# A change to a kernel

A Trainium2 kernel in raw Bass. Each change is traced through the code before it is run; then its result is given, and at the end why.

## The inputs

From the reference program:

~~~python
D_MODEL = 1024
BATCH = 1
SEQ = 256
DEPTH = 1
MEM_LEN = 256
EPS = 1e-6
LRU_WIDTH = 512
LRU_BLOCKS = 8
LRU_BLOCK = LRU_WIDTH // LRU_BLOCKS
CONV_WIDTH = 4
LRU_C = 8.0
MLA_HEADS = 8
QK_NOPE = 64
QK_ROPE = 32
QK_HEAD = QK_NOPE + QK_ROPE
V_DIM = 64
Q_LORA = 256
KV_LORA = 128
MLA_WIDTH = MLA_HEADS * V_DIM
ROPE_THETA = 10000.0
Q_BLOCK = 128
MIX_WIDTH = LRU_WIDTH + MLA_WIDTH
OFF_Y = LRU_WIDTH
OFF_CQ = 2 * LRU_WIDTH
OFF_CKV = OFF_CQ + Q_LORA
OFF_KR = OFF_CKV + KV_LORA
IN_COLS = OFF_KR + QK_ROPE
MEM_HEADS = 4
MEM_HEAD_DIM = 128
MEM_WIDTH = MEM_HEADS * MEM_HEAD_DIM
D_FF = 2816
FFN_CONV = 3
DEPTH_2 = 2
HEAD_DIM = 64
N_ATTN_HEADS = D_MODEL // HEAD_DIM
N_DIFF_HEADS = N_ATTN_HEADS // 4
DIL_GROUPS = ((128, 1), (512, 4), (2048, 16))
HEADS_PER_DIL = (N_ATTN_HEADS - N_DIFF_HEADS) // len(DIL_GROUPS)
N_DIL_HEADS = HEADS_PER_DIL * len(DIL_GROUPS)
DIL_WIDTH = N_DIL_HEADS * HEAD_DIM
DIFF_QK_DIM = HEAD_DIM // 2
DIFF_V_WIDTH = N_DIFF_HEADS * HEAD_DIM
def setup_inputs(seed=0):
    out = dict(first_inputs(seed))
    for name, value in second_inputs(seed + 1).items():
        if name != "x":
            out[name + "_2"] = value
    return out
def setup_inputs(seed=0):
    import zlib
    import numpy as np
    out = dict(_drawn_inputs(seed))
    spreads = {}
    factors = {'lru_b_a': 8.0,
     'lru_b_i': 8.0,
     'mem_attn_norm': 6.776,
     'mem_norm': 3.802,
     'mem_q_norm': 3.429,
     'mem_k_norm': 3.421,
     'ffn_conv_b': 3.707,
     'attn_norm_2': 2.848,
     'dil_q_gain_2': 8.0,
     'dil_k_gain_2': 8.0,
     'diff_q_gain_2': 8.0,
     'diff_k_gain_2': 5.434,
     'diff_lambda_q2_2': 6.539,
     'diff_lambda_k2_2': 2.824,
     'diff_out_gain_2': 24.886,
     'hgrn_norm_2': 33.785,
     'hgrn_out_gain_2': 109.476,
     'ffn_norm_2': 8.0,
     'moe_norm_2': 7.232}
    for name, (base, spread) in spreads.items():
        noise = np.random.default_rng([zlib.crc32(name.encode()), seed]).standard_normal(out[name].shape)
        drawn = base * np.exp(spread * noise) if base else spread * noise
        out[name] = __import__('jax').numpy.asarray(drawn.astype(out[name].dtype))
    for name, factor in factors.items():
        out[name] = (out[name] * factor).astype(out[name].dtype)
    return out
~~~

## The kernel

This version passes the check below. Parts that the changes do not touch are left out, as marked.

~~~python
import math
import numpy as np
import concourse.bass as bass
from concourse import mybir
F32 = mybir.dt.float32
I32 = mybir.dt.int32
U32 = mybir.dt.uint32
ALU = mybir.AluOpType
ACT = mybir.ActivationFunctionType
AX = mybir.AxisListType.X
P = 128
S = 256
WORK = 13312
TT = S // P
D = 1024
KD = D // P
EPS = 1e-6
HALF = 512
UNIT = 2048
RAW = 7
RING = RAW + 3
SPLIT = 3
LRU_W = 512
LC = LRU_W // P
Q_LORA, KV_LORA, ROPE = 256, 128, 32
HEADS, NOPE, QK, VD = 8, 64, 96, 64
TAIL = Q_LORA + KV_LORA + ROPE
D_FF = 2816
FT = D_FF // P
MEM_HEADS = 4
DIL_HEADS = 12
DIFF_HEADS = 4
HG_HEADS, CHUNK = 8, 64
NE, FE = 8, 3584
ECH = FE // HALF
E_UNITS = 6 * ECH
LAM_INIT = 0.8 - 0.6 * math.exp(-0.3 * 0)
FAR = 1.0e32
def offsets(sizes):
    at, out = 0, {}
    for name, n in sizes:
        out[name] = at
        at += n
    return out, at
CONST, N_CONST = offsets([("ident", P), ("ones", P), ("inv_freq", ROPE // 2), ("reset", S),
                          ("chunk_causal", P), ("tie", NE * NE), ("slot", P), ("before", P),
                          ("token", TT), ("out_row", 3 * TT), ("slot1", P), ("slot64", P), ("others", NE),
                          ("turn", NE), ("unit0", NE), ("cap", NE), ("dist", 4 * (P + S))])
COLS, N_COLS = offsets([("attn_norm", KD), ("mem_attn_norm", KD), ("mem_norm", KD), ("ffn_norm", KD),
                        ("attn_norm_2", KD), ("ffn_norm_2", KD), ("hgrn_norm_2", KD), ("moe_norm_2", KD),
                        ("q_a_norm", 2), ("kv_a_norm", 1), ("lru_out_norm", LC), ("mla_out_norm", LC),
                        ("mem_q_norm", 1), ("mem_k_norm", 1), ("lru_conv_w", 8 * LC), ("lru_conv_b", 2 * LC),
                        ("lru_b_a", 2 * LC), ("lru_b_i", 2 * LC), ("lru_lambda", 2 * LC),
                        ("ffn_conv_w", 3 * 2 * FT), ("ffn_conv_b", 2 * FT), ("hgrn_lb_logits_2", 2 * HG_HEADS),
                        ("moe_w_router_2", KD * NE), ("dil_q_gain_2", 1), ("dil_k_gain_2", 1), ("diff_q_gain_2", 1),
                        ("diff_k_gain_2", 1), ("mla_q_norm", 1), ("mla_k_norm", 1),
                        ("hgrn_out_gain_2", 1)])
ROWS, N_ROWS = offsets([("mla_q_norm", QK), ("mla_k_norm", QK), ("diff_lambda_q1_2", 32),
                        ("diff_lambda_k1_2", 32), ("diff_lambda_q2_2", 32), ("diff_lambda_k2_2", 32),
                        ("diff_out_gain_2", 64)])
F32R = mybir.dt.float32r
UNITS_AT, N_FIXED = offsets([("w_in_x", 2), ("w_in_tail", 2), ("w_in_y", 2), ("w_mem_kv", 4), ("w_uq", 1), ("w_ukv", 1), ("w_out", 4),
                             ("w_mem_q", 2), ("w_mem_o", 2), ("w_up", FT), ("w_down", FT // 2), ("attn_w_in", 12),
                             ("attn_w_out", 4), ("ffn_gate_up", FT), ("ffn_w_down", FT // 2), ("hgrn_w_in", 16),
                             ("hgrn_w_out", 4)])
N_UNITS = N_FIXED + NE * E_UNITS
FIRST_RAW = N_FIXED % RAW
assert E_UNITS % RAW == 0 and E_UNITS % SPLIT == 0
EXPERT_ORDER = []
for _c in range(ECH + 1):
    if _c < ECH:
        EXPERT_ORDER += [("gate", _c, 0), ("gate", _c, 1), ("up", _c, 0), ("up", _c, 1)]
    if _c > 0:
        EXPERT_ORDER += [("down", _c - 1, 0), ("down", _c - 1, 1)]
UNIT_OF = {u: j for j, u in enumerate(EXPERT_ORDER)}
NARROW_ORDER = []
for _c in range(ECH + 1):
    if _c < ECH:
        NARROW_ORDER += [("gate", _c, 0), ("up", _c, 0), ("gate", _c, 1), ("up", _c, 1)]
    if _c > 0:
        NARROW_ORDER += [("down", _c - 1, 0), ("down", _c - 1, 1)]
NARROW_OF = {u: j for j, u in enumerate(NARROW_ORDER)}
GROUPS = ((0, 1), (None, 2), (3, 4), (5, 6), (None, 7))
NG, NH = len(GROUPS), sum(_w is not None for _w, _ in GROUPS)
NARROW_IN_PAIRS = []
for _c in range(ECH + 1):
    if _c < ECH:
        NARROW_IN_PAIRS += [("gate", _c, 0), ("gate", _c, 1), ("up", _c, 0), ("up", _c, 1)]
    if _c > 0:
        NARROW_IN_PAIRS += [("down", _c - 1, 0), ("down", _c - 1, 1)]
AHEAD = 4
# ... lines 92 to 99 stand in the diff
    STREAM += [(_g, 1, ("down", ECH - 1, _h)) for _h in range(2)]
STREAM_AT = {_u: N_FIXED + _n for _n, _u in enumerate(STREAM)}
assert len(STREAM) == len(STREAM_AT) == NE * E_UNITS
M = 64
TURN = (0, 1, 2, 6, 3, 7, 4, 5)
OVER = 2 * NE
DIL_SLOPES = [2.0 ** (-8.0 * (h + 1) / 16) for h in range(16)]
NORMS = ["attn_norm", "mem_norm", "mem_attn_norm", "ffn_norm", "attn_norm_2", "ffn_norm_2", "hgrn_norm_2", "moe_norm_2"]
def build(nc, units_d, consts_d, cols_d, rows_d, lru_w_d, x_d, mem_d, pos_d, out_d):
    def sb(name, shape, dt=F32):
        return nc.alloc_sbuf_tensor(name, [P] + shape, dt)
    wh = sb("wh", [SPLIT, UNIT], F32R)
    wl = sb("wl", [SPLIT, UNIT], F32R)
    hT_at = nc.sbuf_base
    hT_both = sb("hT_both", [2, KD, S], F32R)
    hTh, hTl = hT_both[:, 0, :, :], hT_both[:, 1, :, :]
    work_at = nc.sbuf_base
    work_and_x = sb("work_and_x", [WORK + UNIT])
    work = work_and_x[:, 0:WORK]
    x = work_and_x[:, WORK:].rearrange("p (t d) -> p t d", t=TT)
    consts_at = nc.sbuf_base
    consts = sb("consts", [N_CONST])
    cols = sb("cols", [N_COLS])
    rows = sb("rows", [N_ROWS])
    pos = sb("pos", [TT], I32)
    junk = sb("junk", [HALF])
    small = sb("small", [416])
    sb("pad", [(-nc.sbuf_base % 128) // 4])
    raw = sb("raw", [RAW + 1, UNIT])
    xn = raw[:, RAW, :].rearrange("p (t d) -> p t d", t=TT)
    hTh_f, hTl_f = [nc.alloc_sbuf_tensor_at(f"hT_f{i}", [P, KD, S], F32, offset=hT_at + 4 * KD * S * i) for i in range(2)]
    work_r = nc.alloc_sbuf_tensor_at("work_r", [P, WORK], F32R, offset=work_at)
    work_b = nc.alloc_sbuf_tensor_at("work_b", [P, 2 * WORK], mybir.dt.bfloat16, offset=work_at)
    consts_r = nc.alloc_sbuf_tensor_at("consts_r", [P, N_CONST], F32R, offset=consts_at)
    ps = nc.alloc_psum_tensor("ps", [P, 8, HALF], F32)
    taken = [0]
    def tiny(n):
        taken[0] += n
        assert taken[0] <= 416
        return small[:, taken[0] - n:taken[0]]
    def area(at, *shape, of=None):
        n = int(np.prod(shape))
        assert at + n <= WORK
        v = (work if of is None else of)[:, at:at + n]
        if len(shape) == 2:
            v = v.rearrange("p (a b) -> p a b", a=shape[0])
        if len(shape) == 3:
            v = v.rearrange("p (a b c) -> p a b c", a=shape[0], b=shape[1])
        return v
    def routing_area(at, *shape):
        v = consts[:, CONST["dist"] + at:CONST["dist"] + at + int(np.prod(shape))]
        return v if len(shape) == 1 else v.rearrange("p (a b) -> p a b", a=shape[0])
    def const(name, n, at=0):
        return consts[:, CONST[name] + at:CONST[name] + at + n]
    def col(name, c, n=1):
        return cols[:, COLS[name] + c:COLS[name] + c + n]
    def row(name, n):
        return rows[:, ROWS[name]:ROWS[name] + n]
    ident = const("ident", P)
    ones = const("ones", P)
    sems = {}
    SHARED = {
        "oT_hi": dict(mla=4, mem=2, attn=4, hgrn=4), "hid_hi": dict(ffn=FT, ffn2=FT), "hid": dict(ffn=FT, ffn2=FT, narrow=0),
        "att_scores": (8, 4, 20), "att_max": (8, 4, 20), "att_probs": (16, 8, 20),
        "att_transposed": (8, 4, 16), "att_probsT": (8, 4, 16), "att_weighted": (8, 4, 16), "att_out": (8, 4, 16),
        "qkT_ps": dict(mla=8, mem=4, attn=8), "qkT": dict(mla=8, mem=4, attn=8),
        "oT_ps": dict(mla=2, mem=2, attn=4, hgrn=4, narrow=0), "oT": dict(mla=4, mem=2, attn=4, hgrn=4),
        "x_change": dict(mixer=10, memory=5, ffn=14, attn=7, ffn2=14, hgrn=7),
        "ms": dict(latent=1, mla_head=1, lru=1, mla_key=1, mem_k=1, mla=1, mem_q=2, attn_head=4, hgrn=2),
        "std": dict(latent=1, mla_head=1, lru=1, mla_key=1, mem_k=1, mla=1, mem_q=2, attn_head=4, hgrn=2),
        "gu": dict(ffn=FT, ffn2=FT, narrow=0), "in_copied": dict(lru=8, mem=6), "in_read": dict(attn=12, hgrn=14),
        "first": dict(ffn=FT, ffn2=FT, narrow=0), "summed": dict(ffn=FT, ffn2=FT), "gated": dict(lru=1, hgrn=2), "product": dict(lru=2, ffn=FT, ffn2=FT),
        "in": dict(lru=8, mem=8, attn=16, hgrn=24), "gated_sigmoid": dict(ffn=FT, ffn2=FT, narrow=0), "gated_read": dict(ffn=FT, ffn2=FT),
    }
    place = {}
    for shared, parts in SHARED.items():
        start = 0
        for stage, n in (parts.items() if isinstance(parts, dict) else zip(("mla", "mem", "dil"), parts)):
            place[stage + "_" + shared] = (shared, start)
            start += n
# ... lines 180 to 184 left out
    def reached(name, value):
        return sem(name), value + place.get(name, (name, 0))[1]
    def tile_of(name, i):
        return reached(name, 3 * (i // TT) + 2 + i % TT)
    raw_loaded = [sem(f"raw_loaded{i}") for i in range(RAW)] + [sem(name) for name in ("lru_w_loaded", "mem_loaded",)]
# ... lines 190 to 259 left out
    slot, slot1, slot64 = const("slot", P), const("slot1", P), const("slot64", P)
# ... lines 261 to 275 left out
    X_AFTER = {"mixer": 4, "memory": 8, "ffn": 12, "attn2": 16, "ffn2": 20, "hgrn": 24}
    NORM_NEEDS = {"mem_attn_norm": 4, "ffn_norm": 8, "attn_norm_2": 12, "ffn_norm_2": 16, "hgrn_norm_2": 20,
                  "moe_norm_2": 24}
    def rows_of(name):
        return {"mem_attn_norm": area(0, TT, D), "moe_norm_2": area(10240, TT, D)}.get(name, xn)
    def attention_heads(stage):
        if stage == "mla":
            return [dict(q=mqT[0:QK, h, :], k=mkT[0:QK, h, :], dv=VD, v=[mv[:, j, h * VD:(h + 1) * VD] for j in range(2)],
                         out=mo[:, :, h * VD:(h + 1) * VD]) for h in range(HEADS)]
        return [dict(q=eqT[:, h, :], k=ekT[:, h, :], dv=P, v=[ev[:, j, h * P:(h + 1) * P] for j in range(2)],
                     out=eo[:, :, h * P:(h + 1) * P]) for h in range(MEM_HEADS)]
    MEM_OT = (7, 0)
    ATT_HEADS = {s: attention_heads(s) for s in ("mla", "mem")}
    ATT_P = {"mla": (7000, 7512, 11264), "mem": (10240, 10752, 11264)}
    ATT_PT = {"mla": (9048, 9560), "mem": (11776, 12288)}
    heads_st = [sb(f"heads_st{i}", [64]) for i in range(3)]
    att = {s: dict(p=[area(at, HALF) for at in ATT_P[s]], pT=[area(at, HALF) for at in ATT_PT[s]],
                   nmax=tiny(2 * len(ATT_HEADS[s])), sum=tiny(2 * len(ATT_HEADS[s])), inv=tiny(2 * len(ATT_HEADS[s])))
           for s in ATT_HEADS}
    for s in ATT_HEADS:
        att[s]["scale"] = None
    dnmax, dsum, dinv = tiny(40), tiny(40), tiny(16)
    def score_of(i):
        if i < 8:
            b = 32 * (i % 4)
            return 0, slice(b, b + 32), i // 4, const("dist", DIST_W, 3 * DIST_W), DIL_SLOPES[DIL_HEADS + i // 2], 24 + 2 * i
        h = i - 8
        g, hh = h // 4, h % 4
        b = 64 * (hh % 2)
        return g + 1, slice(b, b + 64), hh // 2, const("dist", DIST_W, g * DIST_W), DIL_SLOPES[h], 2 * h
    def value_of(j):
        c = 64 * (j + DIL_HEADS if j < DIFF_HEADS else j - DIFF_HEADS)
        return j // 4, j % 4, slice(c, c + 64)
    def mem_scale(i):
        u = 32 + 4 * (i // 2)
        return heads_st[2][:, u:u + 4].rearrange("p (t h) -> p t h", t=TT)[:, :, i % 2]
    lam4 = tiny(8)
    warm = tiny(1)
    mla_gain = tiny(2)
    sp = {k: tiny(8) for k in ("a", "b", "c", "s", "s2", "p", "out")}
    lat = {k: tiny(4) for k in ("ssq", "ms", "std", "r")}
    k_ssq = tiny(TT)
    q_eps = tiny(TT)
    osq = {k: tiny(2) for k in ("ssq", "ms", "std", "r")}
    att["mla"]["scale"] = heads_st[2][:, 0:2 * HEADS].rearrange("p (t h) -> p t h", t=TT)
    turn_by = [[[junk[:, 256 + 32 * (4 * i + 2 * half + k):288 + 32 * (4 * i + 2 * half + k)].rearrange("p (t c) -> p t c", t=TT)
                 for k in range(2)] for half in range(2)] for i in range(2)]
    rope = {k: area(11096 + 32 * i, TT, ROPE // 2) for i, k in enumerate(("ang", "k", "r", "tmp"))}
    lbs = {k: tiny(8) for k in ("d", "lb", "one_minus")}
    dec = tiny(32)
    attn_ms, attn_std = junk[:, 128:208], junk[:, 208:288]
    rh, rl = sb("rh", [KD * NE], F32R), sb("rl", [KD * NE], F32R)
    alpha = sb("alpha", [2, 24])
    rt = junk[:, 328:408].rearrange("p (i t e) -> p i t e", i=5, t=TT)
    logitsT = work[0:NE, 12992:12992 + S]
    rcmp = [routing_area(HALF + 128 * i, TT * NE * NE) for i in range(2)]
    slots = routing_area(768, NE + OVER + 2, TT)
    places = routing_area(820, NE + OVER, TT)
    gates = routing_area(868, NE + OVER, TT)
    by_turn = routing_area(916, NE, NE)
    place_of, gate_of = routing_area(980, TT, NE), routing_area(996, TT, NE)
    load_of, turn_of, in_turn_of = routing_area(1012, NE), routing_area(1020, NE), routing_area(1028, NE)
    order = sb("order", [NE], I32)
    counted_slots = junk[:, 442:466].rearrange("p (i e) -> p i e", i=TT + 1)
    row_and_gate = junk[:, 466:474].rearrange("p (t c) -> p t c", t=TT)
    narrow_weights, narrow_rows = area(7680, TT, P), routing_area(1036, TT, 4)
    both_rows_and_gates = junk[:, 474:482]
    slot_row_and_gate = junk[:, 474:478]
    out_row = sb("out_row", [3], U32)
    narrow_row_and_gate = junk[:, 478:482]
    over = sb("over", [1], I32)
    xsel = rcmp[1][:, 0:TT * NE].rearrange("p (t e) -> p t e", t=TT)
    rtv = {k: tiny(2) for k in ("v1", "v2", "w1", "w2")}
    posf = tiny(2)
    counts = {}
    def narrow_after(g, c):
        return E_UNITS * g + (4 if c == 0 else 6 * c + 2)
    def group_of(g):
        wide, narrow = GROUPS[g]
        before = sum(w is not None for w, _ in GROUPS[:g])
# ... lines 356 to 363 stand in the diff
    FIRST_PAIR = N_FIXED + RAW + 1
# ... lines 365 to 382 stand in the diff
        ins.then_inc(sem(name), by)
    @block.tensor
    def _(pe):
        newest = [0]
        def unit(n):
            pe.wait_ge(sem("hi_made"), n + 1)
            newest[0] = n
            return wh[:, n % SPLIT, :], wl[:, n % SPLIT, :]
        def rest_made():
            pe.wait_ge(sem("lo_made"), newest[0] + 1)
        def release(n, name):
            released[n] = reached(name, counts[name])
        def split_product(out, terms, first=True, last=True, ready=None, weights="moving", rest=rest_made):
            for j, (sh, sl, mh, ml) in enumerate(terms):
                if ready is not None:
                    ready(j)
                nc.tensor.matmul(out, sh, mh, start=(first and j == 0), stop=False)
                if weights == "moving":
                    nc.tensor.matmul(out, sl, mh, start=False, stop=False)
                else:
                    nc.tensor.matmul(out, sh, ml, start=False, stop=False)
            rest()
            for j, (sh, sl, mh, ml) in enumerate(terms):
                done = last and j == len(terms) - 1
                if weights == "moving":
                    ins = nc.tensor.matmul(out, sh, ml, start=False, stop=done)
                else:
                    ins = nc.tensor.matmul(out, sl, mh, start=False, stop=done)
            return ins
        def by_k(w, k, n):
            return [p[:, 0:k * n].rearrange("p (k n) -> p k n", k=k) for p in w]
        def accumulate(out, pairs, first=True, last=True):
            for j, (l, r) in enumerate(pairs):
                ins = nc.tensor.matmul(out, l, r, start=(first and j == 0), stop=(last and j == len(pairs) - 1))
            return ins
        fresh = [0, 0]
        def keep_running(bank, times, n=S):
            for _ in range(times):
                nc.tensor.matmul(ps[:, bank, 0:n], ident, consts[:, 0:n], start=True, stop=True)
        def norm(name):
            i = NORM_OF[name]
            if name in SCALED_LATER:
                for t in range(TT):
                    for c in range(KD):
                        if c % 4 == 0:
                            pe.wait_ge(*reached("x_ready", NORM_NEEDS[name] - 3 + 2 * t + c // 4))
                        ins = nc.tensor.transpose(ps[:, NORM_BANK[name] + c // 2, (c % 2) * S + t * P:(c % 2) * S + (t + 1) * P],
                                                  x[:, t, c * P:(c + 1) * P], ident)
                        if t == TT - 1 and c % 2 == 1:
                            counted(ins, "norm_transposed")
                fresh[:] = [i, 0]
                return
            if name in BY_TILE:
                for t in range(TT):
                    if name == "hgrn_norm_2":
                        keep_running(0, 4 - 3 * t)
                    pe.wait_ge(*reached("norm_xn", TT * i + t + 1))
                    for c in range(KD):
                        ins = nc.tensor.transpose(ps[:, NORM_BANK[name] + c // 2, (c % 2) * S + t * P:(c % 2) * S + (t + 1) * P],
                                                  rows_of(name)[:, t, c * P:(c + 1) * P], ident)
                        if t == TT - 1 and c % 2 == 1:
                            counted(ins, "norm_transposed")
                fresh[:] = [i, 0]
                return
            pe.wait_ge(*reached("norm_xn", TT * (i + 1)))
            if i == 0:
                pe.wait_ge(*reached("params", 16 * 2))
            for g in range(4):
                for c2 in range(2):
                    for t in range(TT):
                        c = 2 * g + c2
                        ins = nc.tensor.transpose(ps[:, NORM_BANK[name] + g, c2 * S + t * P:c2 * S + (t + 1) * P],
                                                  rows_of(name)[:, t, c * P:(c + 1) * P], ident)
                counted(ins, "norm_transposed")
            fresh[:] = [i, 0]
        def tile_ready(k):
            i, done = fresh
            if k >= done:
                fresh[1] = 2 * (k // 2) + 2
                pe.wait_ge(*reached("norm_out", KD * i + fresh[1]))
# ... lines 463 to 1034 left out
        def hg_oT(half, b):
# ... lines 1036 to 1043 left out
            counted(ins, "hgrn_oT_ps")
# ... lines 1045 to 1169 left out
        def group(g):
# ... lines 1171 to 1204 left out
            def narrow_unit(what):
# ... lines 1206 to 1208 left out
                return raw_at(n).rearrange("p (k n) -> p k n", k=k)
# ... lines 1210 to 1325 left out
                for u, what in enumerate(("gate", "up")):
                    if u == 1 and c > 0:
                        transposed(of, c - 1)
                    for half in range(2):
                        if i == 0 and c == 0 and u == 0:
                            pe.wait_ge(sem("bank7_free"), bank7(2 + 2 * half))
                        w = unit_of((what, c, half))
                        ts = slice(i * P, (i + 1) * P)
                        ins = split_product(ps[:, b + u, :],
                                            [(hTh[:, 4 * half + k, ts], hTl[:, 4 * half + k, ts], w[0][:, k, :], w[1][:, k, :])
                                             for k in range(4)], first=(half == 0), last=(half == 1),
                                            rest=rest_of((what, c, half)))
                        ins.then_inc(sem("unit_used"), 1)
                if c == ECH - 1:
                    pe.wait_ge(sem("weighted"), every(1, 1))
                    pe.wait_ge(sem("bank7_free"), bank7(4 + i))
                    for t in range(TT):
                        ins = nc.tensor.matmul(ps[:, 7, 0:4], Gw[:, t, :], row_and_gate[:, t, :], start=(t == 0), stop=(t == TT - 1))
                    ins.then_inc(sem("bank7_full"), 1)
                if c > 0:
                    pe.wait_ge(sem("expert_hid"), of(ECH, c))
                    if c == 1:
                        pe.wait_ge(sem("y_scaled"), every(2, 2))
                    down(c - 1, 0)
                    if c == ECH - 1:
                        transposed(of, c)
                    down(c - 1, 1)
            if i == 1:
                pe.wait_ge(sem("chosen"), p + (NG + 2))
                pe.wait_ge(sem("bank7_free"), bank7(6))
                for q in range(4):
                    gather(q)
            pe.wait_ge(sem("expert_hid"), of(ECH, ECH))
            for half in range(2):
                down(ECH - 1, half)
        def transposed(of, c):
            pe.wait_ge(sem("hidden"), of(ECH, c + 3))
            if c > 0:
                pe.wait_ge(sem("expert_hid"), of(ECH, c))
            for f in range(4):
                ins = nc.tensor.transpose(ps[:, 6, f * P:(f + 1) * P], eh[c % 2][:, f * P:(f + 1) * P], ident)
            ins.then_inc(sem("hidden_transposed"), 1)
        pe.wait_ge(sem("chosen"), 1)
        for q in range(4):
            if q % 2 == 0:
                pe.wait_ge(sem("tokens_left"), q // 2 + 1)
            gather(q)
        for g in range(NG):
            group(g)
        pe.wait_ge(sem("routed"), 1)
        with nc.tensor.If(nc.tensor.value_load(over[0:1, 0:1], min_val=0, max_val=1)):
            pe.wait_ge(sem("chosen"), NG + 1)
            pe.wait_ge(sem("bank7_free"), NG * 6)
            pe.wait_ge(sem("y_scaled"), 2 * NE + 2)
            for q in range(4):
                gather(q)
            over_experts()
    @block.sync
    def _(sp_):
        sp_.dma_start(cols[:], cols_d).then_inc(sem("cols_loaded"), 16)
        for t in range(TT):
            sp_.dma_start(x[:, t, :], x_d[:, t, :]).then_inc(sem(f"x{t}_loaded"), 16)
        early = CONST["reset"]
        sp_.dma_start(consts[:, 0:early], consts_d[:, 0:early]).then_inc(sem("params"), 16)
        sp_.dma_start(pos[:], pos_d).then_inc(sem("params"), 16)
        def load(n, slot_n, source):
            sp_.dma_start(raw_slot(slot_n), source).then_inc(raw_loaded[slot_n % RAW], 16)
        head = RAW + FIRST_RAW
        for n in range(head):
            if n >= RAW:
                sp_.wait_ge(sem("lo_made"), n - RAW + 1)
            load(n, n, units_d[n])
            if n == 2:
                sp_.dma_start(consts[:, early:CONST["dist"]], consts_d[:, early:CONST["dist"]]).then_inc(sem("consts_loaded"), 16)
            if n == 3:
                sp_.dma_start(lru_w[:], lru_w_d).then_inc(sem("lru_w_loaded"), 16)
            if n == RAW - 1:
                sp_.wait_ge(*reached("norm_transposed", 4))
                sp_.dma_start(mem[:], mem_d).then_inc(sem("mem_loaded"), 16)
                sp_.dma_start(rows[:], rows_d.partition_broadcast(P)).then_inc(sem("rows_loaded"), 16)
# ... lines 1406 to 1412 stand in the diff
                load(None, head + j, units_d[g * RAW + (head + j)])
        for n in range(N_FIXED, N_FIXED + RAW):
            sp_.wait_ge(sem("lo_made"), n - RAW + 1)
            load(None, n, of_pair(n // 2, n % 2))
        def freed(n):
            g, narrow, what = STREAM[n - N_FIXED]
            if narrow:
# ... lines 1420 to 1431 stand in the diff
                for overwritten in (n - RING, n - RING + 1):
                    freed(overwritten)
            else:
                sp_.wait_ge(sem("out_written"), 16 * TT)
                sp_.wait_ge(sem("tokens_left"), 2)
            sp_.dma_start(raw_pair(n), pairs_d[at[GROUPS[g][narrow]] + UNIT_OF[what] // 2]).then_inc(raw_loaded[signal_of(n)], 16)
        def again(n, before, source):
            sp_.wait_ge(sem("lo_made"), before)
            load(None, n, source)
        sp_.wait_ge(sem("routed"), 1)
        with nc.sync.If(nc.sync.value_load(over[0:1, 0:1], min_val=0, max_val=1)):
            sp_.wait_ge(*reached("narrow_gu", NG * E_UNITS))
            made_before = N_FIXED + NH * E_UNITS
            twice = 2 * RAW
            groups = NE * E_UNITS // twice
            for j in range(twice):
                if j < RAW:
                    load(None, N_UNITS + j, of_pair((N_FIXED + j) // 2, j % 2))
                else:
                    again(N_UNITS + j, made_before + j - RAW + 1, of_pair((N_FIXED + j) // 2, j % 2))
            with nc.sync.Fori(1, groups) as g:
                for j in range(twice):
                    again(N_UNITS + j, g * twice + (made_before + j - RAW + 1),
                          of_pair(g * RAW + (N_FIXED + j) // 2, j % 2))
            with nc.sync.Fori(0, groups) as g:
                for j in range(twice):
                    again(N_UNITS + j, g * twice + (made_before + NE * E_UNITS + j - RAW + 1),
                          of_pair(g * RAW + (N_FIXED + j) // 2, j % 2))
            for j in range(SPLIT):
                again(N_UNITS + j, made_before + OVER * E_UNITS + j - RAW + 1, of_pair((N_FIXED + j) // 2, j % 2))
    @block.scalar
    def _(act):
        A = nc.scalar.activation
        made = [0]
        def hi_to(m):
            for n in range(made[0], m):
                act.wait_ge(raw_loaded[n % RAW], 16 * (n // RAW + 1))
                if n >= SPLIT:
                    act.wait_ge(*released[n - SPLIT])
                A(wh[:, n % SPLIT, :], raw_slot(n), ACT.Copy).then_inc(sem("hi_made"), 1)
            made[0] = max(made[0], m)
        def norm_stats(name, tiles=range(TT), last=True):
            i = NORM_OF[name]
            src = mem if name == "mem_norm" else x
            if 0 in tiles:
                if name == "attn_norm":
                    pass
                elif name == "mem_norm":
                    act.wait_ge(*reached("mem_loaded", 16))
                elif name not in SCALED_LATER:
                    A(warm, ones[:, 0:1], ACT.Sqrt)
            for t in tiles:
                if name == "attn_norm":
                    act.wait_ge(*reached(f"x{t}_loaded", 16))
                if name in NORM_NEEDS:
                    act.wait_ge(*reached("x_ready", NORM_NEEDS[name] - (2 if t == 0 else 0)))
                squares = mem_squares if name == "mem_norm" else rows_of(name)
                A(squares[:, t, :], src[:, t, :], ACT.Square, accum_out=ssq[:, 2 * i + t:2 * i + t + 1]).then_inc(sem("norm_ssq"), 1)
                if name in BY_TILE:
                    act.wait_ge(*reached("norm_ms", TT * i + t + 1))
                    A(std[:, 2 * i + t:2 * i + t + 1], msum[:, 2 * i + t:2 * i + t + 1], ACT.Sqrt).then_inc(sem("norm_std"), 1)
            if name in BY_TILE or not last:
                return
            if name == "mem_norm":
                A(warm, ones[:, 0:1], ACT.Sqrt)
            act.wait_ge(*reached("norm_ms", TT * (i + 1)))
            A(std[:, 2 * i:2 * i + 2], msum[:, 2 * i:2 * i + 2], ACT.Sqrt).then_inc(sem("norm_std"), TT)
            if i == 0:
                hi_to(1)
                act.wait_ge(*reached("cols_loaded", 16))
        def norm_high(name, ahead):
            i = NORM_OF[name]
            for c in range(KD):
                act.wait_ge(*reached("norm_transposed", 4 * i + c // 2 + 1))
                A(hTh[:, c, :], ps[:, NORM_BANK[name] + c // 2, (c % 2) * S:(c % 2 + 1) * S], ACT.Identity,
                  scale=col(name, c)).then_inc(sem("norm_hi"), 1)
            hi_to(ahead)
        def norm(name, ahead):
            if name in SCALED_LATER:
                A(warm, ones[:, 0:1], ACT.Sqrt)
                norm_high(name, 0)
                norm_stats(name)
                hi_to(ahead)
# ... lines 1515 to 1523 left out
        def attention(stage, between={}):
            heads, a = ATT_HEADS[stage], att[stage]
            n = len(heads)
            for i in range(n + 1):
                if i < n:
# ... lines 1529 to 1531 left out
                    for t in range(TT):
                        A(a["p"][i % 3][:, t * S:(t + 1) * S], ps[:, i % 2, t * S:(t + 1) * S], ACT.Exp,
                          bias=a["nmax"][:, 2 * i + t:2 * i + t + 1], scale=(a["scale"][:, t, i:i + 1] if a["scale"] is not None else 1.0),
# ... lines 1535 to 1754 left out
        at = UNITS_AT["attn_w_in"]
# ... lines 1756 to 1897 left out
        at = UNITS_AT["hgrn_w_in"]
# ... lines 1899 to 1950 left out
        def out_turned(half, b):
            act.wait_ge(*reached("hgrn_oT_ps", 2 * half + b + 1))
# ... lines 1953 to 2031 left out
        def group(g):
            wide, h, first_s, narrow_s = group_of(g)
            wide_next = g + 1 < NG and GROUPS[g + 1][0] is not None
            def hi(j, g=g):
                n = STREAM_AT[g, 0, EXPERT_ORDER[j]]
                act.wait_ge(*raw_of(n))
                act.wait_ge(sem("unit_used"), E_UNITS * group_of(g)[1] + j + 1)
                A(wh[:, (N_FIXED + j) % SPLIT, :], raw_at(n), ACT.Copy).then_inc(sem("hi_made"), 1)
# ... lines 2040 to 2072 left out
                    act.wait_ge(sem("out_written"), 16 * (TT + first_s))
# ... lines 2074 to 2102 left out
        def expert(p, i):
# ... lines 2104 to 2109 left out
            def hi(j):
                n = N_FIXED + j
                act.wait_ge(raw_again(j)[0], p * (32 * E_UNITS // RAW) + raw_again(i * E_UNITS + j)[1])
# ... lines 2113 to 2117 left out
            for q, (what, c, half) in enumerate(EXPERT_ORDER):
# ... lines 2119 to 2124 left out
                    act.wait_ge(sem("out_written"), every(16, 16 * TT))
# ... lines 2126 to 2145 left out
        with nc.scalar.If(nc.scalar.value_load(over[0:1, 0:1], min_val=0, max_val=1)):
            for r in range(4):
                tokens_high(r, NG * 6 + 1 + r, width=S)
            for n in range(N_UNITS, N_UNITS + SPLIT):
                act.wait_ge(*raw_again(n - N_UNITS))
                act.wait_ge(sem("unit_used"), NH * E_UNITS + n - N_UNITS + 1)
# ... lines 2152 to 2154 left out
    def _(pool):
# ... lines 2156 to 2159 left out
        pool.wait_ge(*reached("hgrn_oT_ps", 4))
        pool.wait_ge(sem("consts_loaded"), 16)
        G_.tensor_copy(before_b, const("before", P)).then_inc(sem("masks"), 1)
# ... lines 2163 to 2165 left out
            pool.dma_start(out_d[:, t, :], x[:, t, :]).then_inc(sem("out_written"), 16)
# ... lines 2167 to 2170 left out
            pool.wait_ge(sem("out_written"), 16 * written)
# ... lines 2172 to 2177 left out
                                  compute_op=ALU.add).then_inc(sem("out_written"), 16)
        def add_halves(e, written, ready):
            pool.wait_ge(sem("bank7_free"), ready)
            pool.wait_ge(sem("out_written"), 16 * written)
# ... lines 2182 to 2186 left out
                                  compute_op=ALU.add).then_inc(sem("out_written"), 16)
        for g, (wide, narrow) in enumerate(GROUPS):
            if wide is not None:
                add_rows(wide, TT + wide, 6 * g + 6)
            add_halves(narrow, TT + narrow, 6 * g + 6)
        pool.wait_ge(sem("out_written"), 16 * (TT + NE))
# ... lines 2193 to 2196 left out
            pool.wait_ge(sem("out_written"), 16 * (TT + NE + OVER))
    @block.vector
    def _(dve):
# ... lines 2200 to 2287 left out
                    V.tensor_tensor(xs, ps[:, bank + 2 * t + h, :], xs, ALU.add).then_inc(sem("x_ready"), 1)
        def attention(stage, between={}):
            heads, a = ATT_HEADS[stage], att[stage]
            n = len(heads)
            for i in range(n + 2):
                if i < n:
# ... lines 2294 to 2296 left out
                    if a["scale"] is not None:
# ... lines 2298 to 2312 left out
        def head_norm(buf, n, w, scratch, ms, stdv, inv, ready, std_sem, std_n, gain, scale):
# ... lines 2314 to 2321 left out
            if gain is not None:
# ... lines 2323 to 2533 left out
                                       op0=ALU.mult, op1=ALU.add).then_inc(sem("x_ready"), 1)
# ... lines 2535 to 2614 left out
        at = UNITS_AT["attn_w_in"]
# ... lines 2616 to 2825 left out
        at = UNITS_AT["hgrn_w_in"]
# ... lines 2827 to 3111 left out
        def group(g):
            wide, h, first_s, narrow_s = group_of(g)
            wide_next = g + 1 < NG and GROUPS[g + 1][0] is not None
            def lo(j, g=g):
                s = (N_FIXED + j) % SPLIT
                dve.wait_ge(sem("hi_made"), N_FIXED + E_UNITS * group_of(g)[1] + j + 1)
                V.tensor_tensor(wl[:, s, :], raw_at(STREAM_AT[g, 0, EXPERT_ORDER[j]]), wh[:, s, :].bitcast(F32),
# ... lines 3119 to 3138 left out
            for c in range(ECH):
# ... lines 3140 to 3156 left out
                if c == 2:
# ... lines 3158 to 3160 left out
                    if wide:
                        weigh(first_s, slot)
# ... lines 3163 to 3180 left out
        def expert(p, i):
# ... lines 3182 to 3195 left out
            for q, (what, c, half) in enumerate(EXPERT_ORDER):
# ... lines 3197 to 3209 left out
                if q == 12:
                    dve.wait_ge(sem("bank7_full"), bank7(4 + i))
                    weigh(p * 2 + (NE + i), slot)
# ... lines 3213 to 3220 left out
        with nc.vector.If(nc.vector.value_load(over[0:1, 0:1], min_val=0, max_val=1)):
# ... lines 3222 to 3226 left out
            for j in range(SPLIT - 1):
                n = N_UNITS + j
# ... lines 3229 to 3233 left out
def constants():
# ... lines 3235 to 3244 left out
    put("slot", np.broadcast_to(p, (P, P)))
# ... lines 3246 to 3268 left out
def lay_out(a):
# ... lines 3270 to 3286 left out
    units = np.zeros((N_UNITS, P, UNIT), np.float32)
# ... lines 3288 to 3294 left out
    def by_halves(at, w, width=HALF):
# ... lines 3296 to 3330 left out
        cut = slice(half * HALF, (half + 1) * HALF)
# ... lines 3332 to 3338 left out
    for e in range(NE):
        for j, (what, c, half) in enumerate(EXPERT_ORDER):
# ... lines 3341 to 3373 left out
~~~

## The check

Each version is built for the chip and then run in the instruction-level simulator with its race detector on. The run must end, and the outputs must be finite and agree with the reference within bounds. A version can fail by a data race, a semaphore race, a deadlock, NaN or inf, wrong values, a read of memory that it has not written, or a refusal by the build. The simulator fills memory that was never written with NaN and refuses most reads of bytes that still belong to an earlier tile.

## Change 1, to the kernel above

~~~diff
--- before.py
+++ after.py
@@ -92,8 +92,9 @@
 STREAM = [(0, 0, _u) for _u in EXPERT_ORDER[:AHEAD]]
 for _g, (_w, _) in enumerate(GROUPS):
     for _c in range(ECH):
-        _at = AHEAD if _c == 0 else 2 + 6 * _c
-        _wide = EXPERT_ORDER[_at:_at + (4 if _c == 0 else 6)] if _w is not None else []
+        _more = 2 if _g == 0 else 0
+        _at = AHEAD if _c == 0 else 2 + 6 * _c + (_more if _c == 1 else 0)
+        _wide = EXPERT_ORDER[_at:_at + (4 + _more if _c == 0 else 6 - _more if _c == 1 else 6)] if _w is not None else []
         STREAM += [(_g, 0, _u) for _u in _wide] + [(_g, 1, _u) for _u in NARROW_IN_PAIRS if _u[1] == _c - (_u[0] == "down")]
     if _g + 1 < NG and GROUPS[_g + 1][0] is not None:
         STREAM += [(_g + 1, 0, _u) for _u in EXPERT_ORDER[:AHEAD]]
@@ -356,8 +357,11 @@
         return wide is not None, before, narrow - (wide is not None), narrow
     def raw_slot(n):
         return raw[:, (n - N_FIXED) % RAW, :]
+    def place_in_ring(n):
+        i = n - N_FIXED
+        return i if i <= RAW else (0, 8, 2, 4, 6)[(i - RAW - 1) // 2 % 5] + i % 2
     def slot_of(n):
-        m = (n - N_FIXED) % RING
+        m = place_in_ring(n) if n >= N_FIXED else None
         return n % RAW if n < N_FIXED else (N_FIXED + m) % RAW if m < RAW else m
     def fixed_loads(slot):
         return len(range(slot, N_FIXED, RAW)) if slot < RAW else 1
@@ -365,18 +369,20 @@
     def signal_of(n):
         return slot_of(n if n < FIRST_PAIR else n - (n - N_FIXED) % 2)
     def raw_of(n):
-        return raw_loaded[signal_of(n)], 16 * (fixed_loads(signal_of(n)) + (n - N_FIXED) // RING + 1)
+        slot = signal_of(n)
+        loads = [m for m in range(N_FIXED, n + 1) if signal_of(m) == slot and (m < FIRST_PAIR or (m - N_FIXED) % 2 == 0)]
+        return raw_loaded[slot], 16 * (fixed_loads(slot) + len(loads))
     def raw_again(j):
         slot = (N_FIXED + j) % RAW
         before = len([n for n in range(N_FIXED, N_UNITS)
                       if signal_of(n) == slot and (n < FIRST_PAIR or (n - N_FIXED) % 2 == 0)])
         return raw_loaded[slot], 16 * (fixed_loads(slot) + before + j // RAW + 1)
     def raw_at(n):
-        m = (n - N_FIXED) % RING
+        m = place_in_ring(n)
         at = WORK - UNIT + UNIT * (m - RAW - 1)
         return raw[:, m, :] if m <= RAW else work_and_x[:, at:at + UNIT]
     def raw_pair(n):
-        m = (n - N_FIXED) % RING
+        m = place_in_ring(n)
         return raw[:, m:m + 2, :].rearrange("p a n -> p (a n)") if m < RAW else work_and_x[:, WORK - UNIT:]
     def counted(ins, name, by=1):
         counts[name] = counts.get(name, 0) + by
@@ -1406,7 +1412,7 @@
         pairs_d = units_d.rearrange("(a b) p n -> a (b p n)", b=2).rearrange("a (p m) -> a p m", p=P)
         def of_pair(pair, half):
             return pairs_d[pair][:, half * UNIT:(half + 1) * UNIT]
-        assert (N_FIXED - head) % RAW == 0 and STREAM[:RAW + 1] == [(0, 0, u) for u in EXPERT_ORDER[:RAW + 1]]
+        assert (N_FIXED - head) % RAW == 0 and STREAM[:RAW + 3] == [(0, 0, u) for u in EXPERT_ORDER[:RAW + 3]]
         with nc.sync.Fori(0, (N_FIXED - head) // RAW) as g:
             for j in range(RAW):
                 sp_.wait_ge(sem("lo_made"), g * RAW + (head + j - RAW + 1))
@@ -1420,12 +1426,15 @@
                 sp_.wait_ge(*reached("narrow_gu", g * E_UNITS + NARROW_OF[what] + 1))
             else:
                 sp_.wait_ge(sem("lo_made"), N_FIXED + group_of(g)[1] * E_UNITS + UNIT_OF[what] + 1)
+        sp_.wait_ge(*reached("hgrn_oT_ps", 4))
+        n = N_FIXED + RAW
+        sp_.dma_start(raw_at(n), of_pair(n // 2, n % 2)).then_inc(raw_loaded[signal_of(n)], 16)
+        for overwritten in (N_FIXED, N_FIXED + 1):
+            freed(overwritten)
+        sp_.dma_start(raw_pair(FIRST_PAIR), pairs_d[FIRST_PAIR // 2]).then_inc(raw_loaded[signal_of(FIRST_PAIR)], 16)
         sp_.wait_ge(sem("ordered"), 1)
         at = [nc.sync.value_load(order[0:1, s:s + 1], min_val=N_FIXED // 2, max_val=(N_FIXED + (NE - 1) * E_UNITS) // 2) for s in range(NE)]
-        sp_.wait_ge(*reached("hgrn_oT_ps", 4))
-        n = N_FIXED + RAW
-        sp_.dma_start(raw_at(n), of_pair(at[0] + RAW // 2, RAW % 2)).then_inc(raw_loaded[signal_of(n)], 16)
-        for n in range(FIRST_PAIR, N_UNITS, 2):
+        for n in range(FIRST_PAIR + 2, N_UNITS, 2):
             g, narrow, what = STREAM[n - N_FIXED]
             assert what[2] == 0 and STREAM[n + 1 - N_FIXED] == (g, narrow, (what[0], what[1], 1))
             if n - RING >= N_FIXED:
~~~

### Trace

1. Hunks in order.
   - `STREAM`: in group 0, chunk 0 takes two more wide units and chunk 1 takes two fewer.
   - `place_in_ring`, `slot_of`, `raw_of`, `raw_at`, `raw_pair`: ring places become 0..7 in order, then pairs at 0, 8, 2, 4, 6 cyclically. Places 8 and 9 are the tail of `work` and all of `x`. The load counts in `raw_of` are now enumerated.
   - The assert on the prefix of `STREAM` grows from RAW + 1 to RAW + 3 units.
   - On the sync queue, the load of unit N_FIXED + RAW and the first pair move ahead of the `ordered` wait, with fixed addresses. The pair loop starts at FIRST_PAIR + 2.

2. Constants. The sizes in `UNITS_AT` add up as 2+2+2+4+1+1+4+2+2+22+11+12+4+22+11+16+4 = 122, so N_FIXED = 122. ECH = 7, E_UNITS = 42, RAW = 7, RING = 10, FIRST_PAIR = 130.

3. Does `STREAM` still hold each unit once?
   - Indices 0..3 are wide 0..3.
   - Group 0, c = 0: `_at` = 4 and 6 units, so wide 4..9 at indices 4..9, then four narrow units at 10..13.
   - c = 1: `_at` = 8 + 2 = 10 and 4 units, so wide 10..13 at 14..17, then six narrow units at 18..23.
   - c = 2: `_at` = 14 and 6 units. The last, c = 6, takes 38..43 cut at 42, and the down pair of the last chunk follows where EXPERT_ORDER places it.
   - Other groups have `_more` = 0 and are as before. Nothing is lost or doubled, and the longer prefix assert (indices 0..9 are wide 0..9) holds.

4. Places by hand, with i = n - 122.
   - i = 0..7 go to 0..7.
   - i = 8, 9 give (0)//2 % 5 = 0, so places 0, 1.
   - i = 10, 11 go to 8, 9; 12, 13 to 2, 3; 14, 15 to 4, 5; 16, 17 to 6, 7; 18, 19 to 0, 1; 20, 21 to 8, 9.
   - A pair therefore overwrites the pair ten units back once i >= 18. Pairs 12, 14 and 16 also overwrite i - 10 = 2, 4, 6.
   - The two exceptions are i = 8, which overwrites units 0 and 1 (eight back), and i = 10, which is the first use of places 8, 9 and overwrites no stream unit.

5. Are the load signals counted right? Pair 130 signals `slot_of(130)` = (122 + 0) % 7 = 3. `raw_of(130)` lists m = 122 and m = 130 for slot 3, hence 16 * (fixed_loads(3) + 2). Unit 131 maps to the same signal through `n - (n - N_FIXED) % 2` and lists the same two loads. Pair 132 signals entry 8, `mem_loaded`, with `fixed_loads(8)` = 1 and one load: 32, after 16 from the memory load. `raw_again` counts the same way, so the counts agree.

6. Are the early fixed addresses the right data? Unit 129 uses `of_pair(64, 1)`. The first pair uses pairs_d[65], and 61 + UNIT_OF[("down", 0, 0)] // 2 = 61 + 4 = 65. The old code read from `at[0]`, while units 122..128 were already loaded from fixed expert-0 addresses, so for those seven units to match, `order[0]` must be expert 0. The data is the same.

7. Is the first pair's write into places 0, 1 ordered? `for overwritten in (N_FIXED, N_FIXED + 1): freed(overwritten)` waits for `lo_made` >= 123 and 124, which follow the last reads of those raw units. The new loads before `ordered` keep `hgrn_oT_ps` for place 7. Other late users of `xn` stand in left-out lines, so that access stays unseen.

8. What guards the first write of places 8, 9? The old code loaded them at n = 130, where n - RING = 120 < 122, so the `else` ran: `sp_.wait_ge(sem("out_written"), 16 * TT)` and `sp_.wait_ge(sem("tokens_left"), 2)`. The new loop starts at n = 132, where n - RING = 122 and `if n - RING >= N_FIXED:` is true. It calls freed(122) and freed(123), that is `lo_made` >= 123 and 124, already met in step 7. The condition stands as context in the diff and is unaltered, and every later n is larger, so the `else` is now dead for every pair. Units 122 and 123 are no longer what this load overwrites.

9. Which accesses did those waits cover? `raw_pair(132)` returns `work_and_x[:, WORK - UNIT:]`, words 11264..15359, which is the end of `work` plus all of `x`.
   - The gpsimd queue runs `pool.dma_start(out_d[:, t, :], x[:, t, :]).then_inc(sem("out_written"), 16)` for both tiles; these read `x`.
   - `rows_of("moe_norm_2")` is area(10240, TT, D), words 10240..12287, overlapping the start of the destination. `tokens_left` appears to mark the end of the use of those rows; its increments are in left-out lines.

10. Could another wait order the store of `x` before this load? The sync queue has passed `hgrn_oT_ps`, `lo_made` 124 and `ordered`. Only the full count on `out_written` shows that the store has finished reading. The Trainium skill's page on DMA says the completion semaphore is the ordering a kernel author has, and that nothing orders DMAs across engines. An indirect path would need the producer of `ordered` or `lo_made` 124 to have waited on `out_written`. The printed waits on it are on gpsimd and in scalar `group` at `16 * (TT + first_s)`. The latter's position is partly unseen, but the first AHEAD units are evidently prepared ahead of it. No printed line gives such a path for `ordered`. The store and the load of `x` are left unordered, a race even if the store usually finishes much earlier.

11. Deadlock from the new order? n = 140 (index 18, narrow gate of chunk 1) now waits for `lo_made` of wide 8 and 9, where the old code waited for narrow units. On the tensor queue narrow chunk 1 follows ten wide units. The splits of units 8 and 9 need units 5 and 6 released from a three-deep `wh`, which is possible at that point. The issue order of `hi` and `lo` is left out, so this remains a small possibility.

12. Weighing. The stream, signals and addresses close. The guard on places 8, 9 does not: the shifted loop makes `n - RING >= N_FIXED` true at 132 and drops both `out_written` and `tokens_left` before `x` and the work tail are overwritten. The forecast is a race between the expert weight load and the store of `x`, perhaps also with readers of the token rows. A pass would need an unseen wait that implies both counts; a deadlock is less likely than the race.

Verdict before the run: it fails with a data race (chance of passing: 9 in 100).

### Result

The version failed with a data race.

~~~text
RaceCondition: Single-core race (core 0)
WRITE(work_and_x) without proper synchronization with prior op READ(work_and_x) that updates out_written to 16, but this WRITE only waited on out_written >= 0. Both are SDMA packets (numbered per (queue, engine) ring, over the whole run, in the order their producers registered them): prior is packets on SWDGE queue 0 (qPoolDynamic) engines 0,1,2,3,4,5,6,7,8,9,10,11,12,13,14,15 (#1 on engine 0); current is packets on HWDGE queue of SP (qSPDynamicHW) engines 0,1,2,3,4,5,6,7,8,9,10,11,12,13,14,15 (#140 on engine 0): different DMA queues, and nothing but a waited semaphore orders packets across qu [cut]
Prior Instruction I-15570 :  PL DMACopy wait:S[x_ready]>=22 out=[dt.float32@out_set:[[2048, 128], [1, 1024]]] in=[dt.float32@work_and_x_set+13312:[[15360, 128], [1, 1024]]] queue=qPoolDynamic mode=Copy oob_is_err=True cce_op=AluOpType.bypass single_packet=False ant_dge_precooked=False  update:S[out_written]+=16
Current Instruction I-10933 :  SP DMACopy out=[dt.float32@work_and_x_set+11264:[[15360, 128], [1, 4096]], R64[SP_bcreg0_lo:SP_bcreg0_hi]] in=[dt.float32@in_units_set:R[SP_tmp_10931][[4096, 128], [1, 4096]], R64[SP_bcreg0_lo:SP_bcreg0_hi]] queue=qSPDynamicHW mode=Copy oob_is_err=True cce_op=AluOpType.bypass single_packet=False ant_dge_precooked=True  update:S[mem_loaded]+=16
~~~

## Trying a fix

Step 8 found it. I-10933 is the n = 132 load into places 8 and 9, from word 11264; I-15570 is gpsimd's store reading `x` from 13312. The load waited for `out_written` >= 0. Only n = 132 needs the `else` waits; later pairs overwrite n - RING.

~~~diff
--- before.py
+++ after.py
@@ -1438,5 +1438,5 @@
             g, narrow, what = STREAM[n - N_FIXED]
             assert what[2] == 0 and STREAM[n + 1 - N_FIXED] == (g, narrow, (what[0], what[1], 1))
-            if n - RING >= N_FIXED:
+            if n > FIRST_PAIR + 2:
                 for overwritten in (n - RING, n - RING + 1):
                     freed(overwritten)
~~~

At n = 132 the test is now false, so the sync queue waits for `out_written` >= 32 and `tokens_left` >= 2 before it writes words 11264 to 15359. From n = 134 on, each pair again waits for the units ten back. Units 122 and 123 were already waited for. The risk that remains is unit 129, now loaded into `xn` before `ordered`, and unseen waits around the first narrow units. Neither looks likely to fail. Chance of passing: 86 in 100.

The patched version passed the check.

The patched version passed, so the check finds both the reported race and the deadlock risk of step 11 closed; it was not run on a chip. The patch cures the fault by restoring the waits on `out_written` and `tokens_left` at the first use of places 8 and 9. It gives up no part of the change: unit 129 and the pair at 130 still load before `ordered`. No other printed place needs mending.

## Why change 1 failed

The rule is in the Trainium skill's DMA page: the ordering a kernel author has between DMAs is the completion semaphore, waited on before the later DMA is issued. Before the change, pair 130 was the first weight load to write the end of `work` and `x`, and it took the `else`, whose wait for `16 * TT` on `out_written` covered both stores of `x`. A chip could therefore store expert weights into the output; not run.

The trace in hindsight. The forecast was right. Step 8 decided it, by evaluating the unaltered condition at n = 132; steps 9 and 10 named the store of `x`.

Step 10 is false in "The printed waits on it are on gpsimd and in scalar `group`": scalar `expert` also prints `act.wait_ge(sem("out_written"), every(16, 16 * TT))`. That is the overflow path, which cannot order pair 132.

Step 10's remark that the first AHEAD units are "evidently prepared ahead" is a guess, and step 11 rested on left-out issue order. The failing run settles that no path covered `out_written`. The pass of the patched version shows no deadlock from the new order, nor a race on place 7, in the simulator. The dropped `tokens_left` wait is also back in it; neither run shows whether its loss was a fault of its own, since the message names only `out_written`.

To carry over. When a change moves the first use of a buffer to another loop index, evaluate at that index the condition that selects the buffer's one-time guard. A context line such as `if n - RING >= N_FIXED:` may silently send it down the other branch.
